# A change to a kernel

A Trainium2 kernel in raw Bass. Each change is traced through the code before it is run; then its result is given, and at the end why.

## The inputs

From the reference program:

~~~python
D_MODEL = 1024
BATCH = 1
SEQ = 1024
DEPTH = 1
CHUNK = 64
GDN_HEADS = 4
GDN_DIM = 128
GDN_WIDTH = GDN_HEADS * GDN_DIM
CONV_WIDTH = 4
RWKV_HEADS = 8
RWKV_DIM = 64
RWKV_WIDTH = RWKV_HEADS * RWKV_DIM
RWKV_DECAY_RANK = 64
RWKV_A_RANK = 64
RWKV_V_RANK = 32
RWKV_G_RANK = 128
SWA_Q_HEADS = 8
SWA_KV_HEADS = 2
SWA_GROUP = SWA_Q_HEADS // SWA_KV_HEADS
SWA_DIM = 64
WINDOW = 128
WINDOW_CHUNKS = WINDOW // CHUNK
N_BRANCH = 3
D_FF = -(-8 * D_MODEL // (3 * 256)) * 256
ALPHA = (2 * DEPTH) ** 0.25
DEEPNORM_BETA = (8 * DEPTH) ** -0.25
LN_EPS = 1e-5
GDN_NORM_EPS = 1e-6
RWKV_LNX_EPS = 64e-5
A_COLS = (GDN_WIDTH, GDN_WIDTH, GDN_WIDTH, GDN_WIDTH, GDN_HEADS, GDN_HEADS)
B_COLS = (RWKV_WIDTH, RWKV_WIDTH, RWKV_WIDTH, RWKV_DECAY_RANK, RWKV_A_RANK, RWKV_G_RANK)
C_COLS = (SWA_Q_HEADS * SWA_DIM, SWA_KV_HEADS * SWA_DIM, SWA_KV_HEADS * SWA_DIM)
G_COLS = (N_BRANCH * D_MODEL,)
GROUP_COLS = (sum(A_COLS), sum(B_COLS), sum(C_COLS), sum(G_COLS))
~~~

The reference program's inputs, by name, type and shape:

~~~text
x: float32 [1, 1024, 1024]
w_in: float32 [1, 1024, 7688]
gdn_conv: float32 [1, 4, 1536]
gdn_a_log: float32 [1, 4]
gdn_dt_bias: float32 [1, 4]
gdn_norm_w: float32 [1, 128]
rwkv_mu: float32 [1, 1792]
rwkv_w0: float32 [1, 512]
rwkv_w_up: float32 [1, 64, 512]
rwkv_a0: float32 [1, 512]
rwkv_a_up: float32 [1, 64, 512]
rwkv_g_up: float32 [1, 128, 512]
rwkv_k_k: float32 [1, 512]
rwkv_k_a: float32 [1, 512]
rwkv_r_k: float32 [1, 8, 64]
rwkv_lnx_w: float32 [1, 512]
rwkv_lnx_b: float32 [1, 512]
rwkv_vres_down: float32 [0, 1024, 32]
rwkv_vres_up: float32 [0, 32, 512]
rwkv_v0: float32 [0, 512]
swa_sinks: float32 [1, 8]
w_branch_a: float32 [1, 512, 1024]
w_branch_b: float32 [1, 512, 1024]
w_branch_c: float32 [1, 512, 1024]
w_out: float32 [1, 1024, 1024]
ln1_w: float32 [1, 1024]
ln1_b: float32 [1, 1024]
ffn_gate: float32 [1, 1024, 2816]
ffn_up: float32 [1, 1024, 2816]
ffn_down: float32 [1, 2816, 1024]
ln2_w: float32 [1, 1024]
ln2_b: float32 [1, 1024]
~~~

## The kernel

This version passes the check below. Parts that the changes do not touch are left out, as marked.

~~~python
import math
from contextlib import ExitStack
import numpy as np
import concourse.bass as bass
from concourse import mybir
F32 = mybir.dt.float32
F32R = mybir.dt.float32r
ALU = mybir.AluOpType
ACT = mybir.ActivationFunctionType
AX = mybir.AxisListType
P = 128
D = 1024
T = 1024
KT = D // P
HALF = 512
C = 64
NCH = T // C
GH, GD = 4, 128
RH, RD = 8, 64
SH, SKV, SD = 8, 2, 64
# ... lines 21 to 28 left out
U_Q, U_K, U_V, U_Z = 0, 4, 8, 12
U_R, U_RK, U_RV, U_WA, U_G = 16, 20, 24, 28, 29
U_SQ, U_SK, U_SV, U_GATE = 30, 34, 35, 36
U_SMALL = ALL_TILES
O_B, O_A, O_R, O_K, O_V, O_GK, O_GKB, O_GQ, O_GQD, O_GV = range(10)
N_OP = 10
R_GC, R_NBEG, R_TAIL, R_BETA, R_EG = range(5)
NPAIR = 6
NB = 32
# ... lines 38 to 64 left out
CONST_AT, CONST = constants()
# ... lines 66 to 75 left out
    def sem(self, name):
        self.sems.append(self.enter_context(self.nc.semaphore(name)))
        return self.sems[-1]
# ... lines 79 to 84 left out
            def _(pool):
                for s in self.sems:
                    pool.sem_clear(s)
# ... lines 88 to 93 left out
def as_f32(t):
    return t.bitcast(F32)
def transpose_x(nc, x, xin, xhi, xlo, tab, const_dram=None, scaled=None):
    with Phase(nc) as local:
        tag = "" if scaled is None else "1"
        bank = [local.enter_context(nc.psum_tensor(f"xt{tag}{b}", [P, HALF], F32)) for b in range(8)]
        landed = [local.sem(f"x_landed{tag}_{i}") for i in range(8)]
        const_landed = local.sem("const_landed" + tag)
        turned = local.sem("x_turned" + tag)
        hi_done = local.sem("x_hi_done" + tag)
        lo_done = local.sem("x_lo_done" + tag)
        block = local.open_block()
        @block.sync
        def _(sp):
            if const_dram is not None:
                sp.dma_start(tab.tile[:, :], const_dram).then_inc(const_landed, 16)
            for i in range(8):
                sp.dma_start(xin[:, i, :], x[i * P:(i + 1) * P, :]).then_inc(landed[i], 16)
# ... lines 112 to 127 left out
        def _(act):
            for n in range(16):
                half, k = n // 8, n % 8
                act.wait_ge(turned, n + 1)
                act.activation(xhi[:, k, half * HALF:(half + 1) * HALF], bank[n % 8][:, :],
                               ACT.Copy).then_inc(hi_done, 1)
        @block.vector
        def _(dve):
            for n in range(16):
                half, k = n // 8, n % 8
                cols = slice(half * HALF, (half + 1) * HALF)
                dve.wait_ge(hi_done, n + 1)
                dve.tensor_tensor(xlo[:, k, cols], bank[n % 8][:, :], as_f32(xhi[:, k, cols]),
                                  ALU.subtract).then_inc(lo_done, 1)
                if scaled is not None and k == KT - 1:
                    dve.tensor_scalar(xin[:, 4 * half:4 * half + 4, :], xin[:, 4 * half:4 * half + 4, :], scaled, None, ALU.mult)
def project_in(nc, w_in, xhi, xlo, u):
    W = 2 * P
    w_rows = w_in.rearrange("(k p) n -> p k n", p=P)
    u_rows = u.rearrange("(n p) t -> p n t", p=P)
    with Phase(nc) as local:
# ... lines 149 to 154 left out
        sem = lambda name: local.sem(name)
        landed = [sem(f"w_landed{b}") for b in range(2)]
        stored = [sem(f"u_stored{b}") for b in range(2)]
        hi_done, lo_done, mm_done, evacuated = sem("w_hi_done"), sem("w_lo_done"), sem("u_mm_done"), sem("u_evac")
        block = local.open_block()
# ... lines 160 to 171 left out
        def _(sp):
            def step(m, j, b, col, row, tiles):
                sp.wait_ge(hi_done, m + 1)
                sp.wait_ge(lo_done, m + 1)
                sp.dma_start(raw[b][:, :, 0:tiles * P],
                             w_rows[:, :, bass.ds(col, tiles * P)]).then_inc(landed[b], 16)
            loads(sp, step)
        @block.vector
        def _(dve):
            dve.sem_inc(hi_done, 2)
            dve.sem_inc(lo_done, 2)
            def step(m, j, b, col, row, tiles):
                n = slice(0, tiles * P)
                dve.wait_ge(landed[b], j * 16 + 16)
                dve.wait_ge(mm_done, m * 2 + 2)
                dve.tensor_copy(whi[b][:, :, n], raw[b][:, :, n]).then_inc(hi_done, 1)
                dve.wait_ge(hi_done, m + 3)
                dve.tensor_tensor(wlo[b][:, :, n], raw[b][:, :, n], as_f32(whi[b][:, :, n]),
                                  ALU.subtract).then_inc(lo_done, 1)
            loads(dve, step)
# ... lines 192 to 211 left out
            def step(m, j, b, col, row, tiles):
                act.wait_ge(stored[b], j * 16 + 16)
                for a in range(tiles):
                    act.wait_ge(mm_done, m * 2 + (a + 5))
                    act.activation(res[b][:, a, :], bank[b][a][:, :, :].rearrange("p h t -> p (h t)"),
                                   ACT.Copy).then_inc(evacuated, 1)
                act.wait_ge(evacuated, m * 2 + (tiles + 4))
                act.dma_start(u_rows[:, bass.ds(row, tiles), :], res[b][:, 0:tiles, :]).then_inc(stored[b], 16)
# ... lines 220 to 222 left out
class SpareColumns:
    def __init__(self, nc, local, w_in, u, xhi, xlo, first, count, per, tiles=None):
# ... lines 225 to 228 left out
        sb = lambda name, shape, dt=F32: [local.enter_context(nc.sbuf_tensor(f"{name}{first}_{b}", shape, dt)) for b in range(2)]
        sem = lambda name: local.sem(f"{name}{first}")
# ... lines 231 to 233 left out
        self.landed, self.stored = [sem(f"sc_landed{b}_") for b in range(2)], [sem(f"sc_stored{b}_") for b in range(2)]
        self.hi_done, self.lo_done, self.mm_done, self.evacuated, self.turns = (
            sem("sc_" + n) for n in ("hi_done", "lo_done", "mm_done", "evacuated", "turns"))
    def load(self, act, m, b):
        w_rows = self.w_in.rearrange("(k p) n -> p k n", p=P)
        row = self.row_of(m)
        in_a = self.tiles is not None and row < A_TILES * P
        col = row + (0 if in_a else REST - A_TILES * P)
        act.dma_start(self.raw[b][:, :, :], w_rows[:, :, bass.ds(col, P)]).then_inc(self.landed[b], 16)
# ... lines 243 to 286 left out
    def run_alone(self, block):
        @block.gpsimd
        def _(pool):
            self.pool_program(pool)
        @block.tensor
        def _(pe):
            self.pe_begin(pe)
            with pe.Fori(0, self.count // self.per) as i:
                for q in range(self.per):
                    self.pe_tile(pe, i, q)
        @block.scalar
        def _(act):
            self.act_begin(act)
            rounds = self.count // self.per
            for i in range(rounds):
                for q in range(self.per):
                    self.act_tile(act, i, q, i == rounds - 1)
            self.act_end(act)
# ... lines 305 to 322 left out
def load_params(nc, sp, par, A, landed):
    n = 0
    def load(name, src, rows=slice(0, P)):
        nonlocal n
        at, width = PARAMS[name]
        sp.dma_start(par.tile[rows, at:at + width] if src.ndim == 2 else src, src).then_inc(landed, 16)
        n += 16
# ... lines 330 to 346 left out
class Chain:
    def __init__(self, eng, sem, base=0):
        self.eng, self.sem, self.base, self.n = eng, sem, base, 0
    def __call__(self, instruction):
        instruction.then_inc(self.sem, 1)
        self.n += 1
        self.eng.wait_ge(self.sem, self.base + self.n)
def prepare_rows(nc, u, rows, egl, par, tab, wa, gl):
    with Phase(nc) as local:
        sb = lambda name, shape: local.enter_context(nc.sbuf_tensor(name, shape, F32))
        sem = lambda name: local.sem(name)
# ... lines 358 to 360 left out
        landed_rows, landed_w, dve_step, act_step = sem("rows_landed"), sem("wg_landed"), sem("rows_dve"), sem("rows_act")
# ... lines 362 to 365 left out
        block = local.open_block()
        chunks = lambda t: t[:, :].rearrange("p (c s) -> p c s", s=C)
# ... lines 368 to 438 left out
def prepare_rwkv(nc, A, u, opnd, bonus, plast, par, tab, wa, xhi, xlo, scratch):
    E5 = -math.exp(-0.5)
    with Phase(nc) as local:
        sb = lambda name, shape: local.enter_context(nc.sbuf_tensor(name, shape, F32))
        sem = lambda name: local.sem(name)
# ... lines 444 to 453 left out
        flat = lambda p: p[:, :, :].rearrange("p h t -> p (h t)")
        landed, up_landed, stored = [sem(f"rkv_landed{n}") for n in range(3)], sem("up_landed"), sem("rw_stored")
        low_done, sig_done, dve_step, lc_done, exp_done = (sem(n) for n in ("low_done", "sig_done", "rw_dve", "lc_done", "rw_exp_done"))
        kk0_done, sq_done, norm_mm, norm_done, rk_done, rk_mm, outs = (
            sem(n) for n in ("kk0_done", "sq_done", "norm_mm", "norm_done", "rk_done", "rk_mm", "rw_outs"))
        round_done, raw_used = sem("rw_round_done"), sem("raw_used")
        block = local.open_block()
        STEPS = 20
# ... lines 462 to 464 left out
        def _(sp):
            sp.sem_inc(round_done, 1)
            def load(i):
                for n, row in enumerate((U_R, U_RK, U_RV)):
                    sp.dma_start(raw[n][:, 1:], u[bass.ds(i * P + row * P, P), :]).then_inc(landed[n], 16)
                sp.dma_start(low_up[0:64, :], A["rwkv_w_up"][0][:, bass.ds(i * P, P)]).then_inc(up_landed, 16)
                sp.dma_start(low_up[64:128, :], A["rwkv_a_up"][0][:, bass.ds(i * P, P)]).then_inc(up_landed, 16)
# ... lines 472 to 485 left out
        def _(pool):
            spare.pool_program(pool)
# ... lines 488 to 570 left out
                step(dve.tensor_tensor(t["bonus"][:, :], flat(b_ps), t["v"][:, :], ALU.mult))
                assert step.n == STEPS
                dve.sem_inc(outs, 1)
def prepare_gdn(nc, A, u, rows, opnd, par, tab, xhi, xlo, scratch):
    with Phase(nc) as local:
        sb = lambda name, shape: local.enter_context(nc.sbuf_tensor(name, shape, F32))
        sem = lambda name: local.sem(name)
# ... lines 578 to 584 left out
        ps = [local.enter_context(nc.psum_tensor(f"g_ps{n}", [P, 2, HALF], F32)) for n in range(2)]
        landed, rows_landed, stored = [sem(f"g_landed{n}") for n in range(3)], sem("g_rows_landed"), sem("g_stored")
        conv_done, silu_done, sq_done, norm_mm, norm_done, dve_step, outs, round_done = (
            sem(n) for n in ("conv_done", "silu_done", "g_sq_done", "g_norm_mm", "g_norm_done", "g_dve", "g_outs", "g_round_done"))
        spare = SpareColumns(nc, local, A["w_in"][0], u, xhi, xlo, U_GATE, 8, 2)
        block = local.open_block()
        taps_done = sem("g_taps")
        @block.sync
        def _(sp):
            def load(i):
                for n, row in enumerate((U_Q, U_K, U_V)):
                    sp.dma_start(raw[n][:, 3:], u[(i + row) * P:(i + row + 1) * P, :]).then_inc(landed[n], 16)
# ... lines 597 to 616 left out
        def _(pool):
            spare.pool_program(pool)
# ... lines 619 to 631 left out
        def _(act):
            spare.act_begin(act)
            for i in range(GH):
# ... lines 635 to 646 left out
                for n, name in enumerate("qk"):
                    act.wait_ge(norm_mm, i * 2 + n + 1)
                    act.activation(nrm[n][:, :], ps[n][:, :, :].rearrange("p h t -> p (h t)"), ACT.Sqrt,
                                   bias=par("eps_" + name), scale=float(GD) if n == 0 else 1.0).then_inc(norm_done, 1)
# ... lines 651 to 654 left out
        def _(dve):
# ... lines 656 to 672 left out
            def scale(i):
# ... lines 674 to 689 left out
def prepare_decays(nc, rows, egl, gates_tile, cols, egl_bc, tab):
    with Phase(nc) as local:
        sb = lambda name, shape: local.enter_context(nc.sbuf_tensor(name, shape, F32))
        sem = lambda name: local.sem(name)
        along, col = sb("gc_along", [P, NCH, 2, C]), sb("gc_col", [P, NCH, 2])
        landed, step_done, exp_done = sem("gc_landed"), sem("gc_step"), sem("gc_exp")
        block = local.open_block()
# ... lines 697 to 715 left out
        def _(dve):
            dve.wait_ge(step_done, 1)
            step = Chain(dve, step_done, 1)
            step(dve.tensor_tensor(along[:, :, :, :], along[:, :, :, :], col[:, :, :].unsqueeze(3).to_broadcast([P, NCH, 2, C]), ALU.subtract))
            step(dve.tensor_scalar(along[:, :, :, :], along[:, :, :, :], 0.0, None, ALU.min))
            dve.wait_ge(exp_done, 1)
            for k, mask in enumerate(("minus_strict", "causal_again")):
                for p in range(2):
                    step(dve.tensor_tensor(gates_tile[:, :, p, k, :], along[:, :, p, :],
                                           tab(mask).unsqueeze(1).to_broadcast([P, NCH, C]), ALU.mult))
        @block.scalar
        def _(act):
            act.wait_ge(step_done, 3)
            act.activation(along[:, :, :, :], along[:, :, :, :], ACT.Exp).then_inc(exp_done, 1)
def rwkv_rows(e):
    return slice(64 * e, 64 * e + 64)
def diagonal_blocks(nc, opnd, gates_tile, nt, tab):
    DEEP = 4
    with Phase(nc) as local:
        sem = lambda name: local.sem(name)
        op = [local.enter_context(nc.sbuf_tensor(f"dop{b}", [P, 4, 4, C], F32)) for b in range(DEEP)]
        n = [local.enter_context(nc.sbuf_tensor(f"dn{b}", [P, NPAIR, C], F32)) for b in range(DEEP)]
        ps = [local.enter_context(nc.psum_tensor(f"dps{b}", [P, 8, C], F32)) for b in range(DEEP)]
        landed, stored = [sem(f"dop_landed{b}") for b in range(DEEP)], [sem(f"nt_stored{b}") for b in range(DEEP)]
        mm_done, masked, turns = sem("d_mm_done"), sem("d_masked"), sem("d_turns")
        block = local.open_block()
        def chunks(eng, step):
            with eng.Fori(0, NCH // DEEP) as i:
                for b in range(DEEP):
                    step(i * DEEP + b, i, b)
        @block.sync
        def _(sp):
            def step(c, i, b):
                sp.wait_ge(mm_done, c + 1)
                for at, first in ((0, O_B), (2, O_GK)):
                    sp.dma_start(op[b][:, at:at + 2, :, :], opnd[bass.ds(c, 1), :, first * 256:(first + 2) * 256].rearrange("o p (n j s) -> p (o n) j s", n=2, j=4)).then_inc(landed[b], 16)
            chunks(sp, step)
# ... lines 753 to 770 left out
        def _(dve):
            dve.sem_inc(masked, 2 * DEEP)
            for b in range(DEEP):
                dve.sem_inc(stored[b], 64)
            def step(c, i, b):
                dve.wait_ge(mm_done, c + (1 + DEEP))
                dve.wait_ge(stored[b], i * 64 + 64)
                dve.tensor_tensor(n[b][:, 0:4, :], ps[b][:, 0:4, :], tab("strict").unsqueeze(1).to_broadcast([P, 4, C]), ALU.mult).then_inc(masked, 1)
                dve.tensor_tensor(n[b][:, 4:6, :], ps[b][:, 4:6, :], gates_tile[:, bass.ds(c, 1), :, 0, :].rearrange("p o g s -> p (o g) s"), ALU.mult).then_inc(masked, 1)
            chunks(dve, step)
        @block.scalar
        def _(act):
            def step(c, i, b):
                act.wait_ge(masked, c * 2 + (2 + 2 * DEEP))
                for q in range(4):
                    t0 = NB * (q % 2)
                    act.dma_start(nt[bass.ds(c, 1), 32 * q:32 * q + 32, :, :].rearrange("o s p t -> s (o p) t"),
                                  n[b][32 * q:32 * q + 32, :, t0:t0 + NB]).then_inc(stored[b], 16)
            chunks(act, step)
            for b in range(DEEP):
                act.wait_ge(stored[b], 64 + 64 * (NCH // DEEP))
def invert_blocks(nc, A, u, xhi, xlo, nt, xinv):
    R = NPAIR // 2
    with Phase(nc) as local:
        sb = lambda name, shape: local.enter_context(nc.sbuf_tensor(name, shape, F32))
        sem = lambda name: local.sem(name)
        n, x, xt = sb("inv_n", [P, R, NB, NB]), sb("inv_x", [P, R, NB, NB]), sb("inv_xt", [P, R, NB, NB])
        prod = sb("inv_prod", [P, R, NB, NB])
        landed, step_done, stored = sem("inv_landed"), [sem(f"inv_step{k}") for k in range(2)], sem("inv_stored")
# ... lines 800 to 803 left out
        block = local.open_block()
        spare.run_alone(block)
        STEPS = 2 + 2 * (NB - 1)
# ... lines 807 to 821 left out
        def _(dve):
            dve.memset(x[:, :, :, :], 0.0).then_inc(cleared, 1)
            dve.wait_ge(cleared, 1)
            def steps(k, part):
                g = part.stop - part.start
                flat = x[:, part, :, :].rearrange("p r i j -> p r (i j)")
# ... lines 828 to 840 left out
def scan_chunks(nc, opnd, xinv, gates_tile, cols, egl_bc, plast, mixed, tab):
    with Phase(nc) as local:
        sem = lambda name: local.sem(name)
# ... lines 844 to 860 left out
        landed, inv_landed, stored = ([sem(f"{n}{b}") for b in range(2)] for n in ("op_landed", "inv_landed", "o_stored"))
        mm_m1, mm_m2, mm_bk, mm_vg, mm_kv, mm_y, mm_zt = (sem("mm_" + n) for n in ("m1", "m2", "bk", "vg", "kv", "y", "zt"))
        mm_r, mm_w, mm_s, mm_o = (sem("mm_" + n) for n in ("r", "w", "s", "o"))
# ... lines 864 to 867 left out
        block = local.open_block()
        bc = lambda name, n: tab(name).unsqueeze(1).to_broadcast([P, n, C])
        both = lambda name: tab(name, 2 * C).rearrange("p (k s) -> p k s", k=2)
        def at_least(eng, s, n, scale=1):
# ... lines 872 to 890 left out
        def _(sp):
            sp.sem_inc(mm_o, 2)
            def load(c, i, b):
                sp.wait_ge(mm_o, c + 1)
                sp.dma_start(op[b][:, :, :, :], opnd[bass.ds(c, 1), :, :].rearrange("o p (n j s) -> p (o n) j s", n=N_OP, j=4)).then_inc(landed[b], 16)
                sp.dma_start(packed[b][:, :, :, :], xinv[bass.ds(c, 1)].rearrange("o r x p t -> r (o x) p t")).then_inc(inv_landed[b], 16)
            with sp.Fori(0, NCH // 2) as i:
                for b in range(2):
                    load(i * 2 + b, i, b)
# ... lines 900 to 1083 left out
        def _(act):
# ... lines 1085 to 1095 left out
            def state(c, i, b):
# ... lines 1097 to 1106 left out
                act.activation(heads[:, :, 1, :], ps_w[:, 256:384].rearrange("p (g s) -> p g s", g=2), ACT.Copy).then_inc(o_done, 1)
                act.wait_ge(o_done, c * 3 + 3)
                act.dma_start(mixed[bass.ds(c, 1)].rearrange("o p n s -> p (o n) s"), o[b][:, :, :]).then_inc(stored[b], 16)
# ... lines 1110 to 1114 left out
        def _(pool):
# ... lines 1116 to 1131 left out
            def state(c, i, b):
                pool.wait_ge(join_done, c + 1)
                pool.wait_ge(s_g_done, c * 2 + 2)
                pool.tensor_tensor(s_dec[b][:, :, :], s_g[b][:, :, :], egl_bc[:, :, bass.ds(c, 1)].to_broadcast([P, GH, GD]), ALU.mult).then_inc(dec_done, 1)
                yield
            run(pool, product, state)
def window_attention(nc, u, attended, par, tab):
    W = 2 * C
    with Phase(nc) as local:
        sem = lambda name: local.sem(name)
# ... lines 1142 to 1147 left out
        landed, stored = [sem(f"at_landed{b}") for b in range(2)], [sem(f"at_stored{b}") for b in range(2)]
        mm_s, mm_v, mm_t, mm_o = (sem("at_mm_" + n) for n in "svto")
        dve_step, shifted, exp_done, p_done, vt_done, pt_done, o_done, padded, turns = (
            sem("at_" + n) for n in ("dve", "shifted", "exp_done", "p_done", "vt_done", "pt_done", "o_done", "padded", "turns"))
        scored, topped, rested = ([sem(f"at_{n}{b}") for b in range(2)] for n in ("scored", "topped", "rested"))
        block = local.open_block()
        STAGES = 8
        def over_chunks(eng, score, gather):
            score(0, 0, True)
            with eng.Fori(0, NCH // 2 - 1) as i:
# ... lines 1158 to 1161 left out
        def _(sp):
            def score(c0, i, first):
                for b in range(2):
                    load(c0 + b, b, first and b == 0)
            def load(c, b, first):
# ... lines 1167 to 1173 left out
                to = slice(W - n, W)
                sp.dma_start(q[b][:, :, :], u[U_SQ * P:(U_SQ + 4) * P, bass.ds(c * C, C)].rearrange("(j p) t -> p j t", p=P)).then_inc(landed[b], 16)
                for g in range(SKV):
                    src = u[U_SK * P + g * SD:U_SK * P + (g + 1) * SD, bass.ds(at, n)]
                    for e in range(2):
                        sp.dma_start(k[b][rwkv_rows(e), g, to], src).then_inc(landed[b], 16)
                sp.dma_start(v[b][:, to], u[U_SV * P:(U_SV + 1) * P, bass.ds(at, n)]).then_inc(landed[b], 16)
            over_chunks(sp, score, lambda *a: None)
        @block.tensor
        def _(pe):
# ... lines 1184 to 1186 left out
            def score_one(c, i, b, first):
# ... lines 1188 to 1197 left out
                pe.transpose(ps_vo[b][:, :], v[b][:, :], tab("ident")).then_inc(mm_v, 1)
# ... lines 1199 to 1203 left out
            def turn_weights(c, b):
                pe.wait_ge(p_done, c + 1)
                pe.wait_ge(pt_done, c + 1)
                for j in range(4):
                    last = pe.transpose(ps_t[b][:, j, :], s[b][:, j, :], tab("ident"))
# ... lines 1209 to 1223 left out
        def _(dve):
            dve.memset(k[0][:, :, 0:C], 0.0).then_inc(dve_step, 1)
            dve.memset(v[0][:, 0:C], 0.0).then_inc(dve_step, 1)
            dve.wait_ge(dve_step, 2)
            dve.sem_inc(padded, 1)
            def score(c0, i, first):
                parts = [one(c0 + b, i, b, first) for b in range(2)]
# ... lines 1231 to 1233 left out
            def one(c, i, b, first):
                at = CONST_AT["alibi10" if first and b == 0 else "alibi00"][0]
                alibi = tab.tile[:, at:at + 4 * W]
                flat = lambda x: x[:, :, :].rearrange("p j k -> p (j k)")
# ... lines 1238 to 1241 left out
                dve.scalar_tensor_tensor(flat(s[b]), flat(ps_s[b]), SD ** -0.5, alibi, ALU.mult, ALU.add).then_inc(scored[b], 1)
# ... lines 1243 to 1250 left out
                dve.tensor_tensor(own[b][:, :], par("sinks", 0, 4), top[b][:, :], ALU.subtract).then_inc(shifted, 1)
                dve.tensor_tensor(s[b][:, :, :], s[b][:, :, :], wide(top[b]), ALU.subtract).then_inc(shifted, 1)
                yield
                dve.wait_ge(exp_done, c * 2 + 2)
                dve.tensor_reduce(rest[b][:, :], s[b][:, :, :], AX.X, ALU.add).then_inc(rested[b], 1)
                yield
                dve.wait_ge(rested[b], i * 3 + 1)
                dve.tensor_tensor(rest[b][:, :], rest[b][:, :], own[b][:, :], ALU.add).then_inc(rested[b], 1)
                yield
                dve.wait_ge(rested[b], i * 3 + 2)
                dve.reciprocal(rest[b][:, :], rest[b][:, :]).then_inc(rested[b], 1)
                yield
                dve.wait_ge(rested[b], i * 3 + 3)
                dve.tensor_tensor(s[b][:, :, :], s[b][:, :, :], wide(rest[b]), ALU.mult).then_inc(p_done, 1)
                yield
            over_chunks(dve, score, lambda *a: None)
        @block.scalar
        def _(act):
            for b in range(2):
                act.sem_inc(stored[b], 16)
            def both(step, c0, i):
                for b in range(2):
                    step(c0 + b, i, b)
            def turn_values(c, i, b):
                act.wait_ge(mm_v, c + 1)
                act.wait_ge(mm_o, c + 1)
                act.activation(vt[b][:, :], ps_vo[b][:, :], ACT.Copy).then_inc(vt_done, 1)
            def exponentials(c, i, b):
                act.wait_ge(shifted, c * 2 + 2)
                act.activation(own[b][:, :], own[b][:, :], ACT.Exp).then_inc(exp_done, 1)
                act.activation(s[b][:, :, :], s[b][:, :, :], ACT.Exp).then_inc(exp_done, 1)
            def copy_weights(c, i, b):
                act.wait_ge(mm_t, c + 1)
                act.activation(pt[b][:, :, :], ps_t[b][:, :, :], ACT.Copy).then_inc(pt_done, 1)
            def store(c, i, b):
                act.wait_ge(mm_o, c + 3)
                act.wait_ge(stored[b], i * 16 + 16)
                act.activation(o[b][:, :, :], ps_o[b][:, :, :], ACT.Copy).then_inc(o_done, 1)
                act.wait_ge(o_done, c + 3)
                act.dma_start(attended[bass.ds(c, 1)].rearrange("o p n s -> p (o n) s"), o[b][:, :, :]).then_inc(stored[b], 16)
            both(turn_values, 0, 0)
            both(exponentials, 0, 0)
            with act.Fori(0, NCH // 2 - 1) as i:
                both(copy_weights, i * 2, i)
                both(turn_values, i * 2 + 2, i + 1)
                both(exponentials, i * 2 + 2, i + 1)
                both(store, i * 2, i)
            both(copy_weights, NCH - 2, NCH // 2 - 1)
            both(store, NCH - 2, NCH // 2 - 1)
# ... lines 1300 to 1338 stand in the diff
                for h in range(2):
# ... lines 1340 to 1416 stand in the diff
        sb = lambda name, shape, dt=F32: local.enter_context(nc.sbuf_tensor(name, shape, dt))
        raw = sb("b_raw", [P, 12, P])
        whi = [sb(f"b_hi{b}", [P, 12, P], F32R) for b in range(2)]
        wlo = [sb(f"b_lo{b}", [P, 12, P], F32R) for b in range(2)]
        gate = [sb(f"b_gate{b}", [P, 3, T]) for b in range(2)]
        total, part = [sb(f"b_total{b}", [P, T]) for b in range(2)], sb("b_part", [P, T])
        ps = [local.enter_context(nc.psum_tensor(f"b_ps{n}", [P, 2, HALF], F32)) for n in range(3)]
        flat = lambda p: p[:, :, :].rearrange("p h t -> p (h t)")
        landed = sem("b_landed")
        gate_landed = [sem(f"b_gate_landed{b}") for b in range(2)]
        stored = [sem(f"b_stored{b}") for b in range(2)]
        hi_done, lo_done, gate_done, mm_done, evac, dve_step, total_done = (
            sem("b_" + n) for n in ("hi_done", "lo_done", "gate_done", "mm_done", "evac", "dve", "total_done"))
        block = local.open_block()
        def tiles(eng, step):
            with eng.Fori(0, KT // 2) as i:
                for b in range(2):
                    step(i * 2 + b, i, b)
        @block.sync
        def _(sp):
            sp.sem_inc(evac, 6)
            sp.sem_inc(lo_done, 2)
            def load(n, b):
                sp.wait_ge(lo_done, n + 2)
                for k, name in enumerate("abc"):
                    sp.dma_start(raw[:, 4 * k:4 * k + 4, :], A["w_branch_" + name][0][:, bass.ds(n * P, P)].rearrange("(k p) n -> p k n", p=P)).then_inc(landed, 16)
                sp.wait_ge(evac, n * 3 + 3)
                for k in range(3):
                    sp.dma_start(gate[b][:, k, :], u[bass.ds(n * P + (U_GATE + 8 * k) * P, P), :]).then_inc(gate_landed[b], 16)
            def store(n, b):
                sp.wait_ge(total_done, n + 1)
                sp.dma_start(merged[bass.ds(n, 1), :, :].rearrange("o p t -> (o p) t"), total[b][:, :]).then_inc(stored[b], 16)
            load(0, 0)
            load(1, 1)
            with sp.Fori(0, KT // 2 - 1) as i:
                for b in range(2):
                    store(i * 2 + b, b)
                    load(i * 2 + (b + 2), b)
# ... lines 1455 to 1459 left out
        def _(act):
            act.sem_inc(mm_done, 6)
            def step(n, i, b):
                act.wait_ge(landed, n * 48 + 48)
                act.wait_ge(mm_done, n * 3 + 3)
                act.activation(whi[b][:, :, :], raw[:, :, :], ACT.Copy).then_inc(hi_done, 1)
                act.wait_ge(gate_landed[b], i * 48 + 48)
                act.activation(gate[b][:, :, :], gate[b][:, :, :], ACT.Sigmoid).then_inc(gate_done, 1)
            tiles(act, step)
        @block.gpsimd
        def _(pool):
            def step(n, i, b):
                pool.wait_ge(hi_done, n + 1)
                pool.tensor_tensor(wlo[b][:, :, :], raw[:, :, :], as_f32(whi[b][:, :, :]), ALU.subtract).then_inc(lo_done, 1)
            tiles(pool, step)
        @block.tensor
        def _(pe):
            def step(n, i, b):
                pe.wait_ge(lo_done, n + 3)
                for k in range(3):
                    pe.wait_ge(evac, n * 3 + (k + 4))
                    for q in range(4):
                        for h in range(2):
                            cols = slice(h * HALF, (h + 1) * HALF)
                            last = split_dot(pe, ps[k][:, h, :], whi[b][:, 4 * k + q, :], wlo[b][:, 4 * k + q, :],
                                             oh[:, 4 * k + q, cols], ol[:, 4 * k + q, cols], q == 0, q == 3)
                    last.then_inc(mm_done, 1)
            tiles(pe, step)
        @block.vector
        def _(dve):
            def step(n, i, b, first=False):
                chain = Chain(dve, dve_step, n)
# ... lines 1492 to 1495 left out
                dve.tensor_tensor(total[b][:, :], flat(ps[0]), gate[b][:, 0, :], ALU.mult).then_inc(evac, 1)
                if not (first and b == 0):
                    dve.wait_ge(total_done, n)
                for k in (1, 2):
                    dve.wait_ge(mm_done, n * 3 + (7 + k))
                    dve.tensor_tensor(part[:, :], flat(ps[k]), gate[b][:, k, :], ALU.mult).then_inc(evac, 1)
                    dve.wait_ge(evac, n * 3 + (7 + k))
                    add = dve.tensor_tensor(total[b][:, :], total[b][:, :], part[:, :], ALU.add)
                    if k == 1:
                        chain(add)
                    else:
                        add.then_inc(total_done, 1)
# ... lines 1508 to 1512 left out
def layer_norm(dve, step, act_root, y, stats, mv, w, b, halves):
# ... lines 1514 to 1517 left out
    step(dve.reciprocal(mv[:, 1:2], mv[:, 1:2]))
    step(dve.tensor_scalar(y, y, mv[:, 0:1], mv[:, 1:2], ALU.subtract, ALU.mult))
    step(dve.tensor_tensor(y, y, w[:, :], ALU.mult))
    step(dve.tensor_tensor(y, y, b[:, :], ALU.add))
def project_out(nc, A, merged, x1, par):
    with Phase(nc) as local:
        sem = lambda name: local.sem(name)
        sb = lambda name, shape, dt=F32: local.enter_context(nc.sbuf_tensor(name, shape, dt))
        raw_m, raw_w = [sb(f"o_raw_m{b}", [P, T]) for b in range(2)], [sb(f"o_raw_w{b}", [P, D]) for b in range(2)]
        mhi, mlo, whi, wlo = (sb("o_" + n, [P, KT, T], F32R) for n in ("mhi", "mlo", "whi", "wlo"))
        x, y = [sb(f"o_x{b}", [P, D]) for b in range(2)], [sb(f"o_y{b}", [P, D]) for b in range(2)]
        ln_w, ln_b, stats, mv = sb("o_ln_w", [P, D]), sb("o_ln_b", [P, D]), sb("o_stats", [P, 2, 6]), sb("o_mv", [P, 2])
        ps = [local.enter_context(nc.psum_tensor(f"o_ps{n}", [P, 2, HALF], F32)) for n in range(4)]
        landed, x_landed, stored = [sem(f"o_landed{b}") for b in range(2)], [sem(f"o_x_landed{b}") for b in range(2)], [sem(f"o_stored{b}") for b in range(2)]
        ln_landed, hi_done, lo_done, mm_done, added, dve_step, mv_done, root_done, y_done = (
            sem("o_" + n) for n in ("ln_landed", "hi_done", "lo_done", "mm_done", "added", "dve", "mv_done", "root_done", "y_done"))
        block = local.open_block()
        @block.sync
        def _(sp):
            for k in range(KT):
                b = k % 2
                if k >= 2:
                    sp.wait_ge(lo_done, 2 * (k - 1))
# ... lines 1541 to 1549 left out
        def _(act):
            for k in range(KT):
                b = k % 2
                act.wait_ge(landed[b], 32 * (k // 2 + 1))
                act.activation(mhi[:, k, :], raw_m[b][:, :], ACT.Copy).then_inc(hi_done, 1)
                act.activation(whi[:, k, :], raw_w[b][:, :], ACT.Copy).then_inc(hi_done, 1)
            for n in range(8):
                act.wait_ge(mv_done, n + 1)
                act.activation(mv[:, 1:2], mv[:, 1:2], ACT.Sqrt, bias=par("eps_ln")).then_inc(root_done, 1)
# ... lines 1559 to 1563 left out
        def _(pe):
            for n in range(8):
                if n >= 4:
                    pe.wait_ge(added, n - 3)
                for h in range(2):
                    for k in range(KT):
                        if n == 0 and h == 0:
                            pe.wait_ge(lo_done, 2 * k + 2)
                        last = split_dot(pe, ps[n % 4][:, h, :], mhi[:, k, n * P:(n + 1) * P], mlo[:, k, n * P:(n + 1) * P],
# ... lines 1573 to 1575 left out
        def _(dve):
            for k in range(KT):
                b = k % 2
                dve.wait_ge(hi_done, 2 * k + 2)
                dve.tensor_tensor(mlo[:, k, :], raw_m[b][:, :], as_f32(mhi[:, k, :]), ALU.subtract).then_inc(lo_done, 1)
                dve.tensor_tensor(wlo[:, k, :], raw_w[b][:, :], as_f32(whi[:, k, :]), ALU.subtract).then_inc(lo_done, 1)
            dve.wait_ge(ln_landed, 32)
            step = Chain(dve, dve_step)
            for n in range(8):
# ... lines 1585 to 1589 left out
                dve.scalar_tensor_tensor(y[b][:, :], x[b][:, :], ALPHA, ps[n % 4][:, :, :].rearrange("p h t -> p (h t)"),
                                         ALU.mult, ALU.add).then_inc(added, 1)
                dve.wait_ge(added, n + 1)
                def root():
                    dve.sem_inc(mv_done, 1)
                    dve.wait_ge(root_done, n + 1)
                layer_norm(dve, step, root, y[b][:, :], stats, mv, ln_w, ln_b, [y[b][:, h * HALF:(h + 1) * HALF] for h in range(2)])
                dve.sem_inc(y_done, 1)
def feed_forward(nc, A, xhi, xlo, y, out, par):
    NF = FF // P
    with Phase(nc) as local:
        sem = lambda name: local.sem(name)
        sb = lambda name, shape, dt=F32: local.enter_context(nc.sbuf_tensor(name, shape, dt))
        NAMES = ("gate", "up", "down")
# ... lines 1604 to 1607 left out
        hhi, hlo = [sb(f"ff_hhi{b}", [P, T], F32R) for b in range(2)], [sb(f"ff_hlo{b}", [P, T], F32R) for b in range(2)]
        ps_g, ps_u = (local.enter_context(nc.psum_tensor("ff_" + n, [P, 2, HALF], F32)) for n in ("ps_g", "ps_u"))
        ps_d = [local.enter_context(nc.psum_tensor(f"ff_d{n}", [P, HALF], F32)) for n in range(4)]
        landed = [sem(f"ff_landed{b}") for b in range(2)]
        hi_done, lo_done, mm_g, mm_u, mm_d, silu_done, mul_done, hhi_done, hlo_done, added = (
            sem("ff_" + n) for n in ("hi_done", "lo_done", "mm_g", "mm_u", "mm_d", "silu_done", "mul_done", "hhi_done", "hlo_done", "added"))
        flat = lambda w: w[:, :, :].rearrange("p k n -> p (k n)")
# ... lines 1615 to 1624 left out
        block = local.open_block()
        @block.sync
        def _(sp):
            sp.sem_inc(lo_done, 6)
            def make(f, i, b):
                sp.wait_ge(lo_done, f * 3 + 3)
                for n in ("gate", "up"):
                    sp.dma_start(raw[b][n][:, :, :], A["ffn_" + n][0][:, bass.ds(f * P, P)].rearrange("(k p) n -> p k n", p=P)).then_inc(landed[b], 16)
                sp.dma_start(flat(raw[b]["down"]), A["ffn_down"][0][bass.ds(f * P, P), :]).then_inc(landed[b], 16)
            steps(sp, make, lambda f, b: None)
        @block.scalar
        def _(act):
# ... lines 1637 to 1639 left out
            def split(b, *names):
                for n in names:
                    act.activation(whi[b][n][:, :, :], raw[b][n][:, :, :], ACT.Copy).then_inc(hi_done, 1)
# ... lines 1643 to 1670 left out
        def _(pool):
            def make(f, i, b):
                for k, n in enumerate(NAMES):
                    pool.wait_ge(hi_done, f * 3 + (k + 1))
                    pool.tensor_tensor(wlo[b][n][:, :, :], raw[b][n][:, :, :], as_f32(whi[b][n][:, :, :]), ALU.subtract).then_inc(lo_done, 1)
            steps(pool, make, lambda f, b: None)
        @block.tensor
        def _(pe):
# ... lines 1679 to 1693 left out
            def add(f, b):
# ... lines 1695 to 1706 left out
        def _(dve):
# ... lines 1708 to 1716 left out
            def add(f, b):
# ... lines 1718 to 1722 left out
    with Phase(nc) as local:
        sem = lambda name: local.sem(name)
        sb = lambda name, shape, dt=F32: local.enter_context(nc.sbuf_tensor(name, shape, dt))
# ... lines 1726 to 1728 left out
        ln_landed, stats_done, mv_done, root_done, rstd_done, norm_done, scale_done, y_done, stored = (
            sem("l_" + n) for n in ("ln_landed", "stats_done", "mv_done", "root_done", "rstd_done", "norm_done", "scale_done", "y_done", "stored"))
        block = local.open_block()
        @block.sync
        def _(sp):
            sp.dma_start(ln_w[:, :], A["ln2_w"].to_broadcast([P, D])).then_inc(ln_landed, 16)
            sp.dma_start(ln_b[:, :], A["ln2_b"].to_broadcast([P, D])).then_inc(ln_landed, 16)
            for n in range(NT):
                sp.wait_ge(y_done, n + 1)
                sp.dma_start(out[0][n * P:(n + 1) * P, :], y[:, n, :]).then_inc(stored, 16)
            sp.wait_ge(stored, 16 * NT)
        @block.scalar
        def _(act):
            act.wait_ge(mv_done, NT)
            act.activation(mv[:, :, 1], mv[:, :, 1], ACT.Sqrt, bias=par("eps_ln")).then_inc(root_done, 1)
# ... lines 1744 to 1770 left out
def hybrid_layer_kernel(nc, A, const_dram, out):
    dram = lambda name, shape: nc.dram_tensor(name, shape, F32, kind="Internal").ap()
    u = dram("u", [(ALL_TILES + 1) * P, T])
    rows, egl = dram("rows", [5, GH, T]), dram("egl", [GH, NCH])
    opnd, bonus = dram("opnd", [NCH, P, N_OP * 4 * C]), dram("bonus", [RH * RD, T])
    nt, xinv = dram("nt", [NCH, P, NPAIR, NB]), dram("xinv", [NCH, P, 2, NPAIR, NB])
    mixed, attended = dram("mixed", [NCH, P, 8, C]), dram("attended", [NCH, P, 4, C])
    merged, x1 = dram("merged", [KT, P, T]), dram("x1", [T, D])
    with ExitStack() as ctx:
        sb = lambda stack, name, shape, dt=F32: stack.enter_context(nc.sbuf_tensor(name, shape, dt))
        par = Params(sb(ctx, "params", [P, N_PARAM]))
        tab = Tables(sb(ctx, "tables", [P, CONST.shape[1]]))
        par_landed = ctx.enter_context(nc.semaphore("par_landed"))
        with ExitStack() as s:
            gl, plast = sb(s, "gl", [P, T]), sb(s, "plast", [P, 4 * NCH])
# ... lines 1786 to 1793 left out
                        def _(pool):
                            pool.wait_ge(par_landed, load_params(nc, pool, par, A, par_landed))
# ... lines 1796 to 1806 left out
            oh, ol = sb(s, "oh", [P, 12, T], F32R), sb(s, "ol", [P, 12, T], F32R)
# ... lines 1808 to 1819 left out
    arrays, A = {}, {}
# ... lines 1821 to 1823 left out
        A[name] = nc.dram_tensor(f"in_{name}", a.shape, mybir.dt.from_np(a.dtype), kind="ExternalInput").ap()
# ... lines 1825 to 1829 left out
~~~

## The check

Each version is built for the chip and then run in the instruction-level simulator with its race detector on. The run must end, and the outputs must be finite and agree with the reference within bounds. A version can fail by a data race, a semaphore race, a deadlock, NaN or inf, wrong values, a read of memory that it has not written, or a refusal by the build. The simulator fills memory that was never written with NaN and refuses most reads of bytes that still belong to an earlier tile.

## Change 1, to the kernel above

~~~diff
--- before.py
+++ after.py
@@ -1300,39 +1300,38 @@
             for b in range(2):
                 act.wait_ge(stored[b], 16 + 16 * (NCH // 2))
 def finish_mixers(nc, A, u, mixed, attended, bonus, gl, oh, ol, par, tab):
+    ROUNDS = 4
     with Phase(nc) as local:
         sb = lambda name, shape: local.enter_context(nc.sbuf_tensor(name, shape, F32))
         sem = lambda name: local.sem(name)
-        t = [{n: sb(f"f_{n}{b}", [P, T]) for n in ("g", "r", "s", "z", "bonus")} for b in range(2)]
-        for shared in ("sq_g", "sq_r", "n_g", "n_r"):
-            t[0][shared] = t[1][shared] = sb("f_" + shared, [P, T])
+        t = [{n: sb(f"f_{n}{b}", [P, T]) for n in ("g", "r", "s", "z", "bonus", "n_g", "n_r")} for b in range(2)]
+        sq_g, sq_r = sb("f_sq_g", [P, T]), sb("f_sq_r", [P, T])
         up = [sb(f"f_up{b}", [P, P]) for b in range(2)]
         ps = {n: local.enter_context(nc.psum_tensor("f_ps_" + n, [P, 2, HALF], F32)) for n in ("mean", "gate", "r", "g")}
         flat = lambda p: p[:, :, :].rearrange("p h t -> p (h t)")
         landed = [{n: sem(f"f_landed_{n}{b}") for n in ("g", "r", "s", "z", "bonus", "up")} for b in range(2)]
         mm_mean, mm_gate, mm_r, mm_g = (sem("f_mm_" + n) for n in ("mean", "gate", "r", "g"))
-        centred, sq_r_done, sq_g_done, root_done, silu_done, dve_step, hi_done, round_done = (
-            sem("f_" + n) for n in ("centred", "sq_r_done", "sq_g_done", "root_done", "silu_done", "dve", "hi_done", "round_done"))
-        tiles_of, landed_of = t, landed
+        centred, sq_r_done, sq_g_done, root_g, root_r, silu_done, dve_step, g_ready, r_ready, hi_done, lo_done = (
+            sem("f_" + n) for n in ("centred", "sq_r_done", "sq_g_done", "root_g", "root_r", "silu_done", "dve", "g_ready", "r_ready", "hi_done", "lo_done"))
         block = local.open_block()
-        STEPS = 11
-        of_tile = lambda src, n: src[:, :, bass.ds(n, 1), :].rearrange("c p o s -> p c (o s)")
+        of_tile = lambda src, n: src[:, :, n:n + 1, :].rearrange("c p o s -> p c (o s)")
         chunks = lambda x: x[:, :].rearrange("p (c s) -> p c s", s=C)
-        def rounds(eng, one):
-            for i in range(4):
-                one(i, i // 2, t[i % 2], up[i % 2], landed[i % 2])
+        first_tile = {"g": 0, "r": 4, "s": 8}
+        lag = lambda i: [("g", i), ("r", i)] if 0 <= i < ROUNDS else []
+        SPLITS = [[("s", i)] * (i < ROUNDS) + lag(i - 1) for i in range(ROUNDS + 1)]
         @block.sync
         def _(sp):
-            sp.sem_inc(round_done, 2)
-            def one(i, j, t, up, landed):
-                sp.wait_ge(round_done, i + 1)
-                sp.dma_start(chunks(t["r"]), of_tile(mixed, i)).then_inc(landed["r"], 16)
-                sp.dma_start(up[:, :], A["rwkv_g_up"][0][:, bass.ds(i * P, P)]).then_inc(landed["up"], 16)
-                sp.dma_start(chunks(t["g"]), of_tile(mixed, i + 4)).then_inc(landed["g"], 16)
-                sp.dma_start(t["z"][:, :], u[bass.ds(i * P + U_Z * P, P), :]).then_inc(landed["z"], 16)
-                sp.dma_start(t["bonus"][:, :], bonus[bass.ds(i * P, P), :]).then_inc(landed["bonus"], 16)
-                sp.dma_start(chunks(t["s"]), of_tile(attended, i)).then_inc(landed["s"], 16)
-            rounds(sp, one)
+            for i in range(ROUNDS):
+                b = i % 2
+                if i >= 2:
+                    sp.wait_ge(lo_done, 3 * (i - 1) + 1)
+                load = lambda name, to, src: sp.dma_start(to, src).then_inc(landed[b][name], 16)
+                load("r", chunks(t[b]["r"]), of_tile(mixed, i))
+                load("g", chunks(t[b]["g"]), of_tile(mixed, i + 4))
+                load("z", t[b]["z"][:, :], u[(i + U_Z) * P:(i + U_Z + 1) * P, :])
+                load("s", chunks(t[b]["s"]), of_tile(attended, i))
+                load("up", up[b][:, :], A["rwkv_g_up"][0][:, i * P:(i + 1) * P])
+                load("bonus", t[b]["bonus"][:, :], bonus[i * P:(i + 1) * P, :])
         @block.tensor
         def _(pe):
             def dot(out, w, x, done):
@@ -1340,77 +1339,83 @@
                     last = pe.matmul(out[:, h, :], w, x[:, h * HALF:(h + 1) * HALF], start=True, stop=True)
                 last.then_inc(done, 1)
             def mean(i):
-                pe.wait_ge(landed_of[i % 2]["r"], i // 2 * 16 + 16)
+                pe.wait_ge(landed[i % 2]["r"], i // 2 * 16 + 16)
                 if i:
                     pe.wait_ge(centred, i)
-                dot(ps["mean"], tab("head_ones"), tiles_of[i % 2]["r"], mm_mean)
-            def one(i, j, t, up, landed):
-                if i == 0:
-                    mean(0)
-                pe.wait_ge(landed["up"], j * 16 + 16)
-                pe.wait_ge(round_done, i + 2)
-                dot(ps["gate"], up[:, :], gl, mm_gate)
+                dot(ps["mean"], tab("head_ones"), t[i % 2]["r"], mm_mean)
+            mean(0)
+            for i in range(ROUNDS):
                 pe.wait_ge(sq_g_done, i + 1)
-                dot(ps["g"], tab("ones"), t["sq_g"], mm_g)
-                if i < 3:
+                if i:
+                    pe.wait_ge(root_g, i)
+                dot(ps["g"], tab("ones"), sq_g, mm_g)
+                if i + 1 < ROUNDS:
                     mean(i + 1)
                 pe.wait_ge(sq_r_done, i + 1)
-                dot(ps["r"], tab("head_ones"), t["sq_r"], mm_r)
-            rounds(pe, one)
+                if i:
+                    pe.wait_ge(root_r, i)
+                dot(ps["r"], tab("head_ones"), sq_r, mm_r)
+                pe.wait_ge(landed[i % 2]["up"], i // 2 * 16 + 16)
+                if i:
+                    pe.wait_ge(r_ready, i)
+                dot(ps["gate"], up[i % 2][:, :], gl, mm_gate)
         @block.scalar
         def _(act):
-            def one(i, j, t, up, landed):
-                act.wait_ge(landed["z"], j * 16 + 16)
-                act.activation(t["z"][:, :], t["z"][:, :], ACT.Silu).then_inc(silu_done, 1)
-                act.wait_ge(landed["g"], j * 16 + 16)
-                act.activation(t["sq_g"][:, :], t["g"][:, :], ACT.Square).then_inc(sq_g_done, 1)
-                act.wait_ge(centred, i + 1)
-                act.activation(t["sq_r"][:, :], t["r"][:, :], ACT.Square).then_inc(sq_r_done, 1)
-                act.wait_ge(mm_g, i + 1)
-                act.wait_ge(round_done, i + 2)
-                act.activation(t["n_g"][:, :], flat(ps["g"]), ACT.Sqrt, bias=par("eps_gdn"), scale=1.0 / GD).then_inc(root_done, 1)
-                act.wait_ge(mm_r, i + 1)
-                act.activation(t["n_r"][:, :], flat(ps["r"]), ACT.Sqrt, bias=par("eps_lnx"), scale=1.0 / RD).then_inc(root_done, 1)
-            rounds(act, one)
+            for i in range(ROUNDS + 1):
+                if i < ROUNDS:
+                    x, on = t[i % 2], landed[i % 2]
+                    act.wait_ge(on["z"], i // 2 * 16 + 16)
+                    act.activation(x["z"][:, :], x["z"][:, :], ACT.Silu).then_inc(silu_done, 1)
+                    act.wait_ge(on["g"], i // 2 * 16 + 16)
+                    act.activation(sq_g[:, :], x["g"][:, :], ACT.Square).then_inc(sq_g_done, 1)
+                    act.wait_ge(centred, i + 1)
+                    act.activation(sq_r[:, :], x["r"][:, :], ACT.Square).then_inc(sq_r_done, 1)
+                    if i >= 2:
+                        act.wait_ge(r_ready, i - 1)
+                    act.wait_ge(mm_g, i + 1)
+                    act.activation(x["n_g"][:, :], flat(ps["g"]), ACT.Sqrt, bias=par("eps_gdn"), scale=1.0 / GD).then_inc(root_g, 1)
+                    act.wait_ge(mm_r, i + 1)
+                    act.activation(x["n_r"][:, :], flat(ps["r"]), ACT.Sqrt, bias=par("eps_lnx"), scale=1.0 / RD).then_inc(root_r, 1)
+                for name, j in SPLITS[i]:
+                    if name == "s":
+                        act.wait_ge(landed[j % 2]["s"], j // 2 * 16 + 16)
+                    else:
+                        act.wait_ge({"g": g_ready, "r": r_ready}[name], j + 1)
+                    act.activation(oh[:, first_tile[name] + j, :], t[j % 2][name][:, :], ACT.Copy).then_inc(hi_done, 1)
+        @block.gpsimd
+        def _(pool):
+            done = 0
+            for splits in SPLITS:
+                for name, j in splits:
+                    done += 1
+                    pool.wait_ge(hi_done, done)
+                    n = first_tile[name] + j
+                    pool.tensor_tensor(ol[:, n, :], t[j % 2][name][:, :], as_f32(oh[:, n, :]), ALU.subtract).then_inc(lo_done, 1)
         @block.vector
         def _(dve):
+            step = Chain(dve, dve_step)
             def centre(i):
-                r = tiles_of[i % 2]["r"]
+                r = t[i % 2]["r"]
                 dve.wait_ge(mm_mean, i + 1)
                 dve.scalar_tensor_tensor(r[:, :], flat(ps["mean"]), -1.0 / RD, r[:, :], ALU.mult, ALU.add).then_inc(centred, 1)
-            def one(i, j, t, up, landed):
-                step = Chain(dve, dve_step, i * STEPS)
-                if i == 0:
-                    centre(0)
-                def split(n, src):
-                    hi, lo = (o[:, bass.ds(i + 4 * n, 1), :].rearrange("p o t -> p (o t)") for o in (oh, ol))
-                    dve.tensor_copy(hi, src[:, :]).then_inc(hi_done, 1)
-                    dve.wait_ge(hi_done, i * 3 + split.n + 1)
-                    split.n += 1
-                    step(dve.tensor_tensor(lo, src[:, :], as_f32(hi), ALU.subtract))
-                split.n = 0
-                dve.wait_ge(landed["s"], j * 16 + 16)
-                split(2, t["s"])
-                dve.wait_ge(root_done, i * 2 + 1)
-                step(dve.reciprocal(t["n_g"][:, :], t["n_g"][:, :]))
-                step(dve.tensor_tensor(t["g"][:, :], t["g"][:, :], t["n_g"][:, :], ALU.mult))
+            centre(0)
+            for i in range(ROUNDS):
+                x, on = t[i % 2], landed[i % 2]
+                dve.wait_ge(root_g, i + 1)
+                step(dve.reciprocal(x["n_g"][:, :], x["n_g"][:, :]))
+                step(dve.tensor_tensor(x["g"][:, :], x["g"][:, :], x["n_g"][:, :], ALU.mult))
                 dve.wait_ge(silu_done, i + 1)
-                step(dve.scalar_tensor_tensor(t["g"][:, :], t["g"][:, :], par("norm_w"), t["z"][:, :], ALU.mult, ALU.mult))
-                split(0, t["g"])
-                if i < 3:
+                dve.scalar_tensor_tensor(x["g"][:, :], x["g"][:, :], par("norm_w"), x["z"][:, :], ALU.mult, ALU.mult).then_inc(g_ready, 1)
+                if i + 1 < ROUNDS:
                     centre(i + 1)
-                dve.wait_ge(root_done, i * 2 + 2)
-                step(dve.reciprocal(t["n_r"][:, :], t["n_r"][:, :]))
-                step(dve.tensor_tensor(t["r"][:, :], t["r"][:, :], t["n_r"][:, :], ALU.mult))
-                step(dve.tensor_scalar(t["r"][:, :], t["r"][:, :], par("lnx_w", i), par("lnx_b", i), ALU.mult, ALU.add))
-                dve.wait_ge(landed["bonus"], j * 16 + 16)
-                step(dve.tensor_tensor(t["r"][:, :], t["r"][:, :], t["bonus"][:, :], ALU.add))
+                dve.wait_ge(root_r, i + 1)
+                step(dve.reciprocal(x["n_r"][:, :], x["n_r"][:, :]))
+                step(dve.tensor_tensor(x["r"][:, :], x["r"][:, :], x["n_r"][:, :], ALU.mult))
+                step(dve.tensor_scalar(x["r"][:, :], x["r"][:, :], par("lnx_w", i), par("lnx_b", i), ALU.mult, ALU.add))
+                dve.wait_ge(on["bonus"], i // 2 * 16 + 16)
+                step(dve.tensor_tensor(x["r"][:, :], x["r"][:, :], x["bonus"][:, :], ALU.add))
                 dve.wait_ge(mm_gate, i + 1)
-                step(dve.tensor_tensor(t["r"][:, :], t["r"][:, :], flat(ps["gate"]), ALU.mult))
-                split(1, t["r"])
-                assert step.n == STEPS, step.n
-                dve.sem_inc(round_done, 1)
-            rounds(dve, one)
+                dve.tensor_tensor(x["r"][:, :], x["r"][:, :], flat(ps["gate"]), ALU.mult).then_inc(r_ready, 1)
 def project_branches(nc, A, u, oh, ol, merged):
     with Phase(nc) as local:
         sem = lambda name: local.sem(name)
~~~

### Trace

1. The hunks in order.
 - Tiles: `n_g` and `n_r` become one per slot; `sq_g` and `sq_r` stay single. Fourteen [P, T] tiles become sixteen.
 - Semaphores: `root_done` splits into `root_g` and `root_r`; `g_ready`, `r_ready` and `lo_done` are new; `round_done` goes.
 - `SPLITS` lists which of s, g, r are split into `oh`/`ol` in each trip, with g and r one trip late.
 - SP: loads for i >= 2 wait on `lo_done`.
 - PE: order is g, mean(i+1), r, gate.
 - ACT: does the hi copies into `oh` at the end of each trip.
 - Pool: a new program writes `ol` and raises `lo_done`.
 - DVE: loses the splits and raises `g_ready` and `r_ready`.

2. Space. Two more 4 KiB tiles make 64 KiB, plus 1 KiB for `up`. `project_branches`, which also takes `oh` and `ol`, allocates 6 + 12 + 12 + 24 + 8 + 4 = 66 KiB per partition in its own phase. Growth is 8 KiB; the total cannot be formed because allocations around the call are left out. PSUM is unchanged: four [P, 2, HALF] tensors, 4 KiB each, fill the eight banks.

3. Legality of the new operands. Pool's `tensor_tensor` reads `t[...]` and `as_f32(oh[...])` and writes `ol`, all SBUF, so the rule in the Trainium skill's PSUM page that GpSimd has no PSUM access is kept. ACT writes `oh` with `ACT.Copy` into an F32R tile, as `whi` is written in `project_branches`. The slice `n:n + 1` has the width of the former `bass.ds(n, 1)`.

4. The split lists by hand. `lag(-1)` is empty, so `SPLITS[0]` = [s0]; `SPLITS[1]` = [s1, g0, r0]; `SPLITS[2]` = [s2, g1, r1]; `SPLITS[3]` = [s3, g2, r2]; `SPLITS[4]` = [g3, r3]. Counts on `hi_done` and `lo_done` are s0=1, s1=2, g0=3, r0=4, s2=5, g1=6, r1=7, up to r3=12. Tile indices 0 to 11 are each written once.

5. Can a load overwrite a slot still in use? `sp.wait_ge(lo_done, 3 * (i - 1) + 1)` asks for 4 at i=2 and 7 at i=3: r0 and r1. Reaching r0 implies `r_ready` 1, hence DVE has used z, bonus, the gate product and n_r of round 0; s0 and g0 were counted earlier. PE's read of `up[0]` precedes `mm_gate` 1, which DVE awaited. The threshold is safe for memory.

6. Are the single tiles and PSUM tiles covered? ACT rewrites `sq_g` in round i after having passed `act.wait_ge(mm_g, i)` in round i-1; `sq_r` likewise through `mm_r`. PE rewrites `ps["g"]` after `root_g` i, `ps["r"]` after `root_r` i, `ps["gate"]` after `r_ready` i, and `ps["mean"]` after `centred` i. ACT rewrites `n_g` and `n_r` at i >= 2 after `r_ready` i-1, DVE's last instruction of round i-2. These accesses are ordered.

7. Is the load threshold reachable, since it now depends on ACT's late splits? First trips: loads 0 and 1 issue without a wait. PE runs `mean(0)`; DVE centres 0; ACT round 0 does Silu, both Squares, then awaits `mm_g` 1. PE round 0 does dot g, `mean(1)` (r of slot 1 landed at 16, `centred` 1 met), dot r giving `mm_r` 1, and the gate dot. ACT writes both roots and copies s0, so `hi_done` = 1 and Pool makes `lo_done` = 1. DVE round 0 finishes: `g_ready` 1, `centred` 2, `r_ready` 1.

8. Middle trip, i=1. ACT does Silu, Square g (`sq_g_done` 2), Square r (`sq_r_done` 2), then `act.wait_ge(mm_g, 2)`. PE round 1 has `sq_g_done` 2 and `root_g` 1, so dot g raises `mm_g` to 2 and ACT takes the g root, `root_g` 2. ACT then stands at `act.wait_ge(mm_r, i + 1)`, needing 2.

9. What does PE do next in round 1? The code is `if i + 1 < ROUNDS: mean(i + 1)` before the r dot. `mean(2)` executes `pe.wait_ge(landed[i % 2]["r"], i // 2 * 16 + 16)`, that is `landed[0]["r"]` at 32. Load 0 gave only 16, so load 2 must complete.

10. Load 2 stands behind `sp.wait_ge(lo_done, 4)`. The fourth increment is Pool's r0, which waits for `hi_done` 4. That is the third copy of `SPLITS[1]` on ACT, and the `for name, j in SPLITS[i]` loop comes after the `mm_r` wait of the same trip. At this point `hi_done` and `lo_done` are both 1.

11. Does anything else supply the missing count? `mm_r` is raised only by `dot(ps["r"], ...)`, which in round 1 follows `mean(2)` on PE. `lo_done` is raised only by Pool, and no `sem_inc` seeds it. Both PE and ACT take their printed programs in order; the Trainium skill's PSUM page states that matmuls start in program order and ScalarE's queue is strict FIFO. The ring is therefore closed: ACT awaits `mm_r` 2, PE awaits `landed[0]["r"]` 32, SP awaits `lo_done` 4, Pool awaits `hi_done` 4, ACT has not reached it.

12. DVE cannot break it. In round 1 it may form g1 and raise `g_ready` 2, then `centre(2)` awaits `mm_mean` 3, which is also behind `mean(2)`. The removed scheme let DVE split r0 in its own round, so its round counter did not pass through ACT's later trip.

13. Weighing. Memory ordering checks out through the printed waits, and the operand checks raise no objection. The ring of steps 8 to 11 does not depend on timing: each wait is certain and each sole producer is behind another member. The forecast is a hang in round 1 of `finish_mixers`, before any output is formed.

Verdict before the run: it deadlocks (chance of passing: 3 in 100).

### Result

The version deadlocked.

~~~text
DeadlockException: Deadlock detected!
simulate(): machine quiescent with 28 timeline(s) still parked — deadlock:
  core 0 I-5948: parked on SemWait { wait: SyncWait { sync_type: semaphore, id: 151, ant_name: Some("f_lo_done"), wait_mode: sem_ge_imm, wait_value: Some(4), wait_reg: None }, receive_overhead_ns: 0 }
  core 0 I-5984: parked on SemWait { wait: SyncWait { sync_type: semaphore, id: 134, ant_name: Some("f_landed_r0"), wait_mode: sem_ge_imm, wait_value: Some(32), wait_reg: None }, receive_overhead_ns: 12 }
  core 0 I-6046: parked on SemWait { wait: SyncWait { sync_type: semaphore, id: 121, ant_name: Some("f_mm_r"), wait_mode: sem_ge_imm, wait_value: Some(2), wait_reg: None }, receive_overhead_ns: 8 }
  core 0 I-6096: parked on SemWait { wait: SyncWait { sync_type: semaphore, id: 152, ant_name: Some("f_hi_done"), wait_mode: sem_ge_imm, wait_value: Some(2), wait_reg: None }, receive_overhead_ns: 35 }
[cut]
~~~

## Trying a fix

Steps 9 to 11 found it: f_landed_r0 at 32 is PE in `mean(2)`, f_lo_done 4 is SP, f_mm_r 2 is ACT, f_hi_done 2 is Pool (s1, where step 11 wrote 4). The rest is cut. `mean(i + 1)` must follow the r dot.

~~~diff
--- before.py
+++ after.py
@@ -1350,6 +1350,4 @@
                     pe.wait_ge(root_g, i)
                 dot(ps["g"], tab("ones"), sq_g, mm_g)
-                if i + 1 < ROUNDS:
-                    mean(i + 1)
                 pe.wait_ge(sq_r_done, i + 1)
                 if i:
@@ -1360,4 +1358,6 @@
                     pe.wait_ge(r_ready, i)
                 dot(ps["gate"], up[i % 2][:, :], gl, mm_gate)
+                if i + 1 < ROUNDS:
+                    mean(i + 1)
         @block.scalar
         def _(act):
~~~

In round 1 the r dot now needs only `sq_r_done` 2 and `root_r` 1, so ACT reaches s1, g0 and r0, `lo_done` gets to 4 and load 2 issues. The gate dot needs `r_ready` 1, from DVE round 0. `centre(2)` then waits for a reachable `mm_mean` 3; round 2 repeats with count 7. No tile or count changes. The remaining risk is a race or wrong value that the hang hid. Chance of passing: 90 in 100.

The patched version passed the check.

The run confirms that moving `mean(i + 1)` lets every round finish; it was not run on a chip. The patch cures the fault. It gives up issuing `mean(i + 1)` before the r and gate dots, so `centre(i + 1)` waits behind them. "must follow the r dot" is too strong: running the `SPLITS[i]` loop before `act.wait_ge(mm_r, i + 1)` would also open the ring, though that was not tried.

## Why change 1 failed

In-order queues with sole producers decide the case: a count cannot arrive when its one producer stands behind a wait that needs it. In the earlier kernel `mean(i + 1)` also preceded the r dot, but load 2 waited for `round_done` 3, which DVE raised at the end of round 0. A chip would hang too: the Trainium skill's hang page lists unsatisfiable semaphore waits as a cause (not run).

The trace in hindsight. Steps 8 to 10 decided it, and they hold.

Step 11 is false in "Pool awaits `hi_done` 4": with `hi_done` at 1, Pool is parked on 2, for s1, the first entry of `SPLITS[1]`; 4 is its later wait for r0. The ring is unaffected, since ACT supplies both counts from the same unreached loop.

Step 2 left the space total open because lines are left out. The failing version was built and reached the simulator, and the patched version passed with the same tiles, so the allocations fit.

To carry over. When work that frees a load's buffer moves, follow the load's wait value to the instruction that raises it, and check that no engine must consume that load before that instruction can issue.
